# Expert dispatch: token indices for the routed slots and the bounds-checked row gathers that use them

A Trainium2 kernel in raw Bass, reviewed for correctness before it was run.

## The reference

~~~python
import math
import jax, jax.numpy as jnp
from jax import lax
import numpy as np
D_MODEL = 1024
BATCH = 1
SEQ = 1024
DEPTH = 2
F32 = jnp.float32
EPS = 1e-6
Q_BLOCK = 128
ROPE_THETA = 500000.0
ROT_FRACTION = 4
SSD_HEADS = 4
SSD_HEAD_DIM = 64
SSD_D_INNER = SSD_HEADS * SSD_HEAD_DIM
SSD_GROUPS = 2
SSD_STATE = 128
SSD_CONV = 4
SSD_CONV_DIM = SSD_D_INNER + 2 * SSD_GROUPS * SSD_STATE
SSD_CHUNK = 128
DSA_HEADS = 4
DSA_HEAD_DIM = 64
IDX_HEADS = 8
IDX_DIM = 64
IDX_TOPK_MAX = 256
MLA_HEADS = 4
MLA_Q_RANK = 256
MLA_KV_RANK = 128
MLA_NOPE = 64
MLA_ROPE = 32
MLA_V = 64
FOX_HEADS = 4
FOX_HEAD_DIM = 64
FOX_FORGET_BIAS_INIT = 2.0
MIX_WIDTH = SSD_D_INNER + DSA_HEADS * DSA_HEAD_DIM + MLA_HEADS * MLA_V + FOX_HEADS * FOX_HEAD_DIM
IN_SPLITS = (SSD_D_INNER, SSD_CONV_DIM, SSD_HEADS,
             DSA_HEADS * DSA_HEAD_DIM, DSA_HEAD_DIM, DSA_HEAD_DIM, IDX_HEADS * IDX_DIM, IDX_DIM, IDX_HEADS,
             MLA_Q_RANK, MLA_KV_RANK, MLA_ROPE,
             FOX_HEADS * FOX_HEAD_DIM, FOX_HEADS * FOX_HEAD_DIM, FOX_HEADS * FOX_HEAD_DIM, FOX_HEADS)
IN_COLS = sum(IN_SPLITS)
MOE_GROUPS = 4
MOE_EXPERTS_PER_GROUP = 8
MOE_EXPERTS = MOE_GROUPS * MOE_EXPERTS_PER_GROUP
MOE_TOPK = 2
MOE_FF = 256
MOE_BLOCK = 128
kernel_name = 'hybrid_ssd_dsa_mla_fox_hmoe'
def rmsnorm(x, g):
    xf = x.astype(F32)
    y = xf * lax.rsqrt(jnp.mean(xf * xf, axis=-1, keepdims=True) + EPS) * g.astype(F32)
    return y.astype(x.dtype)
def rope(x, positions, rot_dim):
    half = rot_dim // 2
    inv = ROPE_THETA ** (-jnp.arange(half, dtype=F32) / half)
    ang = positions.astype(F32)[..., None] * inv
    cos = jnp.cos(ang)[:, :, None, :]
    sin = jnp.sin(ang)[:, :, None, :]
    xr = x[..., :rot_dim].astype(F32)
    x1, x2 = xr[..., :half], xr[..., half:]
    rot = jnp.concatenate([x1 * cos - x2 * sin, x2 * cos + x1 * sin], axis=-1).astype(x.dtype)
    return jnp.concatenate([rot, x[..., rot_dim:]], axis=-1)
def split_points():
    pts, acc = [], 0
    for w in IN_SPLITS[:-1]:
        acc += w
        pts.append(acc)
    return pts
def ssd_scan(xh, dt, a, bh, ch):
    b, s, h, p = xh.shape
    n = bh.shape[-1]
    c = s // SSD_CHUNK
    xh = xh.astype(F32).reshape(b, c, SSD_CHUNK, h, p)
    bh = bh.astype(F32).reshape(b, c, SSD_CHUNK, h, n)
    ch = ch.astype(F32).reshape(b, c, SSD_CHUNK, h, n)
    dt = dt.reshape(b, c, SSD_CHUNK, h)
    a_cs = jnp.cumsum(jnp.moveaxis(dt * a, -1, 1), axis=-1)
    tri = jnp.tril(jnp.ones((SSD_CHUNK, SSD_CHUNK), dtype=bool))
    seg = jnp.exp(jnp.where(tri, a_cs[..., :, None] - a_cs[..., None, :], -jnp.inf))
    xdt = xh * dt[..., None]
    y_diag = jnp.einsum('bcqhn,bckhn,bhcqk,bckhp->bcqhp', ch, bh, seg, xdt)
    decay_to_end = jnp.exp(a_cs[..., -1:] - a_cs)
    chunk_states = jnp.einsum('bckhn,bhck,bckhp->cbhpn', bh, decay_to_end, xdt)
    chunk_decay = jnp.moveaxis(jnp.exp(a_cs[..., -1]), -1, 0)
    def step(state, inp):
        st, dec = inp
        return state * dec[..., None, None] + st, state
    _, prev = lax.scan(step, jnp.zeros((b, h, p, n), F32), (chunk_states, chunk_decay))
    y_off = jnp.einsum('bcqhn,cbhpn,bhcq->bcqhp', ch, prev, jnp.exp(a_cs))
    return (y_diag + y_off).reshape(b, s, h, p)
def ssd_mixer(z, xbc, dt_raw, conv_w, conv_b, dt_bias, a_log, d_skip, norm_w):
    b, s, _ = z.shape
    xbc = lax.conv_general_dilated(xbc, conv_w[:, None, :].astype(xbc.dtype), window_strides=(1,),
                                   padding=[(SSD_CONV - 1, 0)], dimension_numbers=('NWC', 'WIO', 'NWC'),
                                   feature_group_count=SSD_CONV_DIM) + conv_b
    xbc = jax.nn.silu(xbc)
    xs = xbc[..., :SSD_D_INNER]
    bm = xbc[..., SSD_D_INNER:SSD_D_INNER + SSD_GROUPS * SSD_STATE]
    cm = xbc[..., SSD_D_INNER + SSD_GROUPS * SSD_STATE:]
    rep = SSD_HEADS // SSD_GROUPS
    xh = xs.reshape(b, s, SSD_HEADS, SSD_HEAD_DIM)
    bh = jnp.repeat(bm.reshape(b, s, SSD_GROUPS, SSD_STATE), rep, axis=2)
    ch = jnp.repeat(cm.reshape(b, s, SSD_GROUPS, SSD_STATE), rep, axis=2)
    dt = jax.nn.softplus(dt_raw.astype(F32) + dt_bias.astype(F32))
    a = -jnp.exp(a_log.astype(F32))
    y = ssd_scan(xh, dt, a, bh, ch) + d_skip.astype(F32)[:, None] * xh.astype(F32)
    y = y.reshape(b, s, SSD_D_INNER)
    return rmsnorm(y * jax.nn.silu(z.astype(F32)), norm_w)
def blocked_causal_attention(q, k, v, fcum=None):
    b, s, h, dq = q.shape
    dv = v.shape[-1]
    scale = dq ** -0.5
    k_pos = jnp.arange(s)
    f_t = None if fcum is None else jnp.moveaxis(fcum, 1, 2)
    def one(i):
        start = i * Q_BLOCK
        q_blk = lax.dynamic_slice_in_dim(q, start, Q_BLOCK, axis=1)
        logits = jnp.einsum('bqhd,bkhd->bhqk', q_blk, k).astype(F32) * scale
        if f_t is not None:
            f_q = lax.dynamic_slice_in_dim(f_t, start, Q_BLOCK, axis=2)
            logits = logits + f_q[..., :, None] - f_t[:, :, None, :]
        q_pos = start + jnp.arange(Q_BLOCK)
        mask = k_pos[None, :] <= q_pos[:, None]
        p = jax.nn.softmax(jnp.where(mask, logits, -jnp.inf), axis=-1)
        return jnp.einsum('bhqk,bkhd->bqhd', p.astype(v.dtype), v)
    out = lax.map(one, jnp.arange(s // Q_BLOCK))
    return jnp.moveaxis(out, 0, 1).reshape(b, s, h * dv)
def dsa_mixer(q, k, v, q_idx, k_idx, w_idx, positions, n_sel):
    b, s, _ = q.shape
    q = rope(q.reshape(b, s, DSA_HEADS, DSA_HEAD_DIM), positions, DSA_HEAD_DIM // ROT_FRACTION)
    k = rope(k[:, :, None, :], positions, DSA_HEAD_DIM // ROT_FRACTION)[:, :, 0]
    q_idx = rope(q_idx.reshape(b, s, IDX_HEADS, IDX_DIM), positions, IDX_DIM // ROT_FRACTION)
    k_idx = rope(k_idx[:, :, None, :], positions, IDX_DIM // ROT_FRACTION)[:, :, 0]
    w_idx = w_idx.astype(F32) * (IDX_HEADS * IDX_DIM) ** -0.5
    scale = DSA_HEAD_DIM ** -0.5
    k_pos = jnp.arange(s)
    bidx = jnp.arange(b)[:, None, None]
    def one(i):
        start = i * Q_BLOCK
        q_blk = lax.dynamic_slice_in_dim(q, start, Q_BLOCK, axis=1)
        qi_blk = lax.dynamic_slice_in_dim(q_idx, start, Q_BLOCK, axis=1)
        wi_blk = lax.dynamic_slice_in_dim(w_idx, start, Q_BLOCK, axis=1)
        q_pos = start + jnp.arange(Q_BLOCK)
        rel = jax.nn.relu(jnp.einsum('bqjd,bkd->bqjk', qi_blk, k_idx).astype(F32))
        score = jnp.einsum('bqjk,bqj->bqk', rel, wi_blk)
        score = jnp.where((k_pos[None, :] <= q_pos[:, None])[None], score, -jnp.inf)
        _, sel = lax.top_k(score, n_sel)
        k_sel = k[bidx, sel]
        v_sel = v[bidx, sel]
        logits = jnp.einsum('bqhd,bqnd->bhqn', q_blk, k_sel).astype(F32) * scale
        valid = (sel <= q_pos[None, :, None])[:, None]
        p = jax.nn.softmax(jnp.where(valid, logits, -jnp.inf), axis=-1)
        return jnp.einsum('bhqn,bqnd->bqhd', p.astype(v.dtype), v_sel)
    out = lax.map(one, jnp.arange(s // Q_BLOCK))
    return jnp.moveaxis(out, 0, 1).reshape(b, s, DSA_HEADS * DSA_HEAD_DIM)
def mla_mixer(c_q, c_kv, k_rope, positions, q_norm, w_uq, kv_norm, w_ukv):
    b, s, _ = c_q.shape
    qf = (rmsnorm(c_q, q_norm) @ w_uq).reshape(b, s, MLA_HEADS, MLA_NOPE + MLA_ROPE)
    kvf = (rmsnorm(c_kv, kv_norm) @ w_ukv).reshape(b, s, MLA_HEADS, MLA_NOPE + MLA_V)
    q_pe = rope(qf[..., MLA_NOPE:], positions, MLA_ROPE)
    k_pe = rope(k_rope[:, :, None, :], positions, MLA_ROPE)
    q = jnp.concatenate([qf[..., :MLA_NOPE], q_pe], axis=-1)
    k = jnp.concatenate([kvf[..., :MLA_NOPE], jnp.broadcast_to(k_pe, (b, s, MLA_HEADS, MLA_ROPE))], axis=-1)
    v = kvf[..., MLA_NOPE:]
    return blocked_causal_attention(q, k, v)
def fox_mixer(q, k, v, f_raw, f_bias):
    b, s, _ = q.shape
    shp = (b, s, FOX_HEADS, FOX_HEAD_DIM)
    log_f = jax.nn.log_sigmoid(f_raw.astype(F32) + f_bias.astype(F32))
    fcum = jnp.cumsum(log_f, axis=1)
    return blocked_causal_attention(q.reshape(shp), k.reshape(shp), v.reshape(shp), fcum)
def hier_moe(h, w_rg, b_rg, w_re, b_re, w_gate, w_up, w_down):
    t, d = h.shape
    g_prob = jax.nn.softmax((h @ w_rg + b_rg).astype(F32), axis=-1)
    g_p, g_idx = lax.top_k(g_prob, 1)
    e_logits = (h @ w_re + b_re).astype(F32).reshape(t, MOE_GROUPS, MOE_EXPERTS_PER_GROUP)
    e_in = jnp.take_along_axis(e_logits, g_idx[:, :, None], axis=1)[:, 0]
    e_top, e_loc = lax.top_k(e_in, MOE_TOPK)
    e_w = jax.nn.softmax(e_top, axis=-1) * g_p
    e_id = g_idx * MOE_EXPERTS_PER_GROUP + e_loc
    n_assign = t * MOE_TOPK
    flat_e = e_id.reshape(-1)
    flat_tok = jnp.repeat(jnp.arange(t, dtype=jnp.int32), MOE_TOPK)
    flat_w = e_w.reshape(-1)
    order = jnp.argsort(flat_e)
    se, stok, sw = flat_e[order], flat_tok[order], flat_w[order]
    counts = jnp.bincount(flat_e, length=MOE_EXPERTS)
    starts = jnp.cumsum(counts) - counts
    pcounts = ((counts + MOE_BLOCK - 1) // MOE_BLOCK) * MOE_BLOCK
    pends = jnp.cumsum(pcounts)
    pstarts = pends - pcounts
    dest = pstarts[se] + (jnp.arange(n_assign) - starts[se])
    n_slots = n_assign + MOE_EXPERTS * MOE_BLOCK
    n_slots = ((n_slots + MOE_BLOCK - 1) // MOE_BLOCK) * MOE_BLOCK
    slot_tok = jnp.zeros((n_slots,), jnp.int32).at[dest].set(stok)
    slot_w = jnp.zeros((n_slots,), F32).at[dest].set(sw)
    n_blocks = n_slots // MOE_BLOCK
    block_e = jnp.minimum(jnp.searchsorted(pends, jnp.arange(n_blocks) * MOE_BLOCK, side='right'), MOE_EXPERTS - 1)
    xs = h[slot_tok].reshape(n_blocks, MOE_BLOCK, d)
    def expert_block(args):
        xb, e = args
        return (jax.nn.silu(xb @ w_gate[e]) * (xb @ w_up[e])) @ w_down[e]
    ys = lax.map(expert_block, (xs, block_e)).reshape(n_slots, d)
    return jax.ops.segment_sum(ys * slot_w[:, None].astype(ys.dtype), slot_tok, num_segments=t)
def setup_inputs(seed: int = 0) -> dict:
    key = jax.random.key(seed)
    ks = jax.random.split(key, 28)
    L, D = DEPTH, D_MODEL
    def nrm(k, shape, scale):
        return jax.random.normal(k, shape, F32) * scale
    x = jax.random.normal(ks[0], (BATCH, SEQ, D), F32)
    positions = jnp.broadcast_to(jnp.arange(SEQ, dtype=jnp.int32), (BATCH, SEQ))
    norm_mix = 1.0 + nrm(ks[1], (L, D), 0.02)
    w_in = nrm(ks[2], (L, D, IN_COLS), D ** -0.5)
    ssd_conv_w = nrm(ks[3], (L, SSD_CONV, SSD_CONV_DIM), SSD_CONV ** -0.5)
    ssd_conv_b = nrm(ks[4], (L, SSD_CONV_DIM), 0.02)
    dt0 = jnp.exp(jax.random.uniform(ks[5], (L, SSD_HEADS), F32, math.log(1e-3), math.log(1e-1)))
    ssd_dt_bias = dt0 + jnp.log(-jnp.expm1(-dt0))
    ssd_a_log = jnp.log(jax.random.uniform(ks[6], (L, SSD_HEADS), F32, 1.0, 16.0))
    ssd_d = 1.0 + nrm(ks[7], (L, SSD_HEADS), 0.1)
    ssd_norm = 1.0 + nrm(ks[8], (L, SSD_D_INNER), 0.02)
    mla_q_norm = 1.0 + nrm(ks[9], (L, MLA_Q_RANK), 0.02)
    mla_w_uq = nrm(ks[10], (L, MLA_Q_RANK, MLA_HEADS * (MLA_NOPE + MLA_ROPE)), MLA_Q_RANK ** -0.5)
    mla_kv_norm = 1.0 + nrm(ks[11], (L, MLA_KV_RANK), 0.02)
    mla_w_ukv = nrm(ks[12], (L, MLA_KV_RANK, MLA_HEADS * (MLA_NOPE + MLA_V)), MLA_KV_RANK ** -0.5)
    fox_f_bias = FOX_FORGET_BIAS_INIT + nrm(ks[13], (L, FOX_HEADS), 0.1)
    w_out = nrm(ks[14], (L, MIX_WIDTH, D), 0.5 * MIX_WIDTH ** -0.5)
    norm_ffn = 1.0 + nrm(ks[15], (L, D), 0.02)
    router_group_w = nrm(ks[16], (L, D, MOE_GROUPS), D ** -0.5)
    router_group_b = nrm(ks[17], (L, MOE_GROUPS), 0.01)
    router_expert_w = nrm(ks[18], (L, D, MOE_EXPERTS), D ** -0.5)
    router_expert_b = nrm(ks[19], (L, MOE_EXPERTS), 0.01)
    expert_w_gate = nrm(ks[20], (L, MOE_EXPERTS, D, MOE_FF), D ** -0.5)
    expert_w_up = nrm(ks[21], (L, MOE_EXPERTS, D, MOE_FF), D ** -0.5)
    expert_w_down = nrm(ks[22], (L, MOE_EXPERTS, MOE_FF, D), MOE_FF ** -0.5)
    final_norm = 1.0 + nrm(ks[23], (D,), 0.02)
    return {'x': x, 'positions': positions, 'norm_mix': norm_mix, 'w_in': w_in,
            'ssd_conv_w': ssd_conv_w, 'ssd_conv_b': ssd_conv_b, 'ssd_dt_bias': ssd_dt_bias,
            'ssd_a_log': ssd_a_log, 'ssd_d': ssd_d, 'ssd_norm': ssd_norm,
            'mla_q_norm': mla_q_norm, 'mla_w_uq': mla_w_uq, 'mla_kv_norm': mla_kv_norm, 'mla_w_ukv': mla_w_ukv,
            'fox_f_bias': fox_f_bias, 'w_out': w_out, 'norm_ffn': norm_ffn,
            'router_group_w': router_group_w, 'router_group_b': router_group_b,
            'router_expert_w': router_expert_w, 'router_expert_b': router_expert_b,
            'expert_w_gate': expert_w_gate, 'expert_w_up': expert_w_up, 'expert_w_down': expert_w_down,
            'final_norm': final_norm}
def reference(x, positions, norm_mix, w_in, ssd_conv_w, ssd_conv_b, ssd_dt_bias, ssd_a_log, ssd_d, ssd_norm,
              mla_q_norm, mla_w_uq, mla_kv_norm, mla_w_ukv, fox_f_bias, w_out, norm_ffn,
              router_group_w, router_group_b, router_expert_w, router_expert_b,
              expert_w_gate, expert_w_up, expert_w_down, final_norm):
    b, s, _ = x.shape
    n_sel = min(IDX_TOPK_MAX, s // 4)
    pts = split_points()
    for l in range(DEPTH):
        h = rmsnorm(x, norm_mix[l])
        proj = h @ w_in[l]
        (ssd_z, ssd_xbc, ssd_dt, dsa_q, dsa_k, dsa_v, idx_q, idx_k, idx_w,
         mla_cq, mla_ckv, mla_kr, fox_q, fox_k, fox_v, fox_f) = jnp.split(proj, pts, axis=-1)
        y_ssd = ssd_mixer(ssd_z, ssd_xbc, ssd_dt, ssd_conv_w[l], ssd_conv_b[l], ssd_dt_bias[l],
                          ssd_a_log[l], ssd_d[l], ssd_norm[l])
        y_dsa = dsa_mixer(dsa_q, dsa_k, dsa_v, idx_q, idx_k, idx_w, positions, n_sel)
        y_mla = mla_mixer(mla_cq, mla_ckv, mla_kr, positions, mla_q_norm[l], mla_w_uq[l], mla_kv_norm[l], mla_w_ukv[l])
        y_fox = fox_mixer(fox_q, fox_k, fox_v, fox_f, fox_f_bias[l])
        heads = jnp.concatenate([y_ssd.astype(x.dtype), y_dsa.astype(x.dtype),
                                 y_mla.astype(x.dtype), y_fox.astype(x.dtype)], axis=-1)
        x = x + heads @ w_out[l]
        h2 = rmsnorm(x, norm_ffn[l]).reshape(b * s, D_MODEL)
        y_ffn = hier_moe(h2, router_group_w[l], router_group_b[l], router_expert_w[l], router_expert_b[l],
                         expert_w_gate[l], expert_w_up[l], expert_w_down[l])
        x = x + y_ffn.reshape(b, s, D_MODEL).astype(x.dtype)
    return rmsnorm(x, final_norm)
_drawn_inputs = setup_inputs
def setup_inputs(seed=0):
    import zlib
    import numpy as np
    out = dict(_drawn_inputs(seed))
    spreads = {}
    factors = {'mla_q_norm': 5.86,
     'mla_kv_norm': 4.741,
     'fox_f_bias': 2.667,
     'router_group_b': 3.258,
     'final_norm': 2.909}
    for name, (base, spread) in spreads.items():
        noise = np.random.default_rng([zlib.crc32(name.encode()), seed]).standard_normal(out[name].shape)
        drawn = base * np.exp(spread * noise) if base else spread * noise
        out[name] = __import__('jax').numpy.asarray(drawn.astype(out[name].dtype))
    for name, factor in factors.items():
        out[name] = (out[name] * factor).astype(out[name].dtype)
    return out
~~~

## The kernel before

This version passed the check below.

Parts that the change does not touch are left out, as marked.

~~~python
from contextlib import ExitStack
import numpy as np
import concourse.bass as bass
from concourse import mybir
F32 = mybir.dt.float32
I32 = mybir.dt.int32
BF16 = mybir.dt.bfloat16
F16 = mybir.dt.float16
ALU = mybir.AluOpType
ACT = mybir.ActivationFunctionType
AX_X = mybir.AxisListType.X
P = 128
EPS = 1e-6
NEG = -1e30
DEPTH, SEQ, D = 2, 1024, 1024
T = SEQ // P
K = D // P
HALF = 512
NH, HD = 4, 64
CONV, CONV_DIM = 4, 768
CB = CONV_DIM // P
IDX_HEADS = 8
TOPK = 256
Q_RANK, KV_RANK, NOPE, ROPE_D = 256, 128, 64, 32
DQ = NOPE + ROPE_D
GROUPS, PER_GROUP, FF = 4, 8, 256
EXPERTS = GROUPS * PER_GROUP
N_ASSIGN = 2 * SEQ
OVER = N_ASSIGN // P - 1
NW = 4
QUADS = EXPERTS // NW
SINGLES = EXPERTS // 2
HALF_P = P // 2
QUAD_UNITS = 3
QUAD_SINGLES = QUAD_UNITS - 1
UNITS = QUADS * QUAD_UNITS
BLOCKS = UNITS + OVER
SLOT_ROWS = BLOCKS + 1
THETA = 500000.0
COLS = dict(z=(0, 256), xbc=(256, 1024), dt=(1024, 1028), dsa=(1028, 1412), idxq=(1412, 1924),
# ... lines 41 to 56 left out
def trunk(nc, x_in, positions, norm_mix, w_in, conv_w, conv_b, dt_bias, a_log, ssd_d, ssd_norm,
# ... lines 58 to 61 left out
    with ctx:
        def sb(name, shape, dt=F32):
            return ctx.enter_context(nc.sbuf_tensor(name, shape, dt))
        X = sb("residual", [P, T, D])
        HT = sb("normed_cols", [P, K, SEQ])
        YT = sb("heads_cols", [P, K, SEQ])
        WR = sb("w_ring", [P, 2, K, HALF])
        G = sb("group_arena", [P, 17024])
# ... lines 70 to 109 left out
        PS = [ctx.enter_context(nc.psum_tensor(f"bank{i}", [P, 2 * HALF], F32)) for i in range(4)]
# ... lines 111 to 113 left out
        def sem(name):
            s = ctx.enter_context(nc.semaphore(name))
            layer_sems.append(s)
            return s
        layer_done = ctx.enter_context(nc.semaphore("layer_done"))
        wait_carrier = ctx.enter_context(nc.semaphore("wait_carrier"))
        layer_go = ctx.enter_context(nc.semaphore("layer_go"))
        pos_in = ctx.enter_context(nc.semaphore("pos_in"))
        gains_in = ctx.enter_context(nc.semaphore("gains_in"))
        x_in_sem = [ctx.enter_context(nc.semaphore(f"x_in{i}")) for i in range(T // 2)]
        out_stored = ctx.enter_context(nc.semaphore("out_stored"))
        first_w = ctx.enter_context(nc.semaphore("first_w"))
        setup_dma2 = ctx.enter_context(nc.semaphore("setup_dma2"))
        setup_zero = ctx.enter_context(nc.semaphore("setup_zero"))
        setup_done = ctx.enter_context(nc.semaphore("setup_done"))
        setup_pool = ctx.enter_context(nc.semaphore("setup_pool"))
        setup_vec = ctx.enter_context(nc.semaphore("setup_vec"))
        setup_ang = ctx.enter_context(nc.semaphore("setup_ang"))
# ... lines 132 to 238 left out
        CHUNKS = [
# ... lines 240 to 248 left out
        SSD_CHUNKS, DSA_CHUNKS, LATER_CHUNKS = (0, 1, 2), (3, 4), (5, 6, 7)
        OUT_CHUNK = len(CHUNKS)
# ... lines 251 to 254 left out
        CONV_ORDER = (4, 5, 0, 1, 2, 3)
        PHASE = {name: i for i, name in enumerate(("ssd_proj", "dsa_proj", "dsa", "mla_proj",
                                                   "fox", "experts"))}
        N_STAGED = 3 * T
        FIRST_USES = 4
# ... lines 260 to 272 left out
        z = g(0, T, 256)
        raw = g(2048, CB, SEQ + 3)
        xc = YT[:, 2:8, :]
        dt_rows = g(12320, T, NH)
# ... lines 277 to 294 left out
        vD = g(16384, T, HD)
        qTd = g(12288, 2, SEQ)
        kTd = g(14336, SEQ)
        kTd_odd = g(15360, SEQ)
        qTi = g(0, 4, SEQ)
        kTi = g(15360, SEQ)
        WIDE, NARROW = (T - 1, T - 2, T - 3), range(2, T - 3)
        SLOTS = [(t, pair) for t in reversed(range(2, T)) for pair in range(IDX_HEADS // 2)]
        IDX_UNITS = [(t, pair, c0, min(c0 + HALF, (t + 1) * P)) for t, pair in SLOTS for c0 in range(0, (t + 1) * P, HALF)]
        LATER_STEPS = [1 if t == T - 1 else 2 for t, _ in SLOTS]
        WIDEST_SLOTS = [slot for slot in range(5, len(SLOTS)) if slot != 22]
        LATER_ROUNDS = [2, 3, 5, 7, 9, 12, 14, 16, 18, 20, 22] + list(range(24, 31))
        WIDEST_ROUNDS = [n for n in range(24) if n not in LATER_ROUNDS]
        flipped = {T - 3: g(10176, (T - 2) * P), T - 2: YT[:, 6, 0:(T - 1) * P], T - 1: YT[:, 7, :]}
        junk = {}
        at, junk_at = 8640, 10944
        for t in NARROW:
            flipped[t] = g(at, (t + 1) * P)
            junk[t] = g(junk_at, (t + 1) * P // 2, dt=BF16)
            at += (t + 1) * P
            junk_at += (t + 1) * P // 2
        wide_junk = g(10944, HALF, dt=BF16)
        sign_junk = g(11712, HALF, dt=BF16)
        SIGN_SCALE = float(2 ** 24)
        pick_sign = g(8640, SEQ).bitcast(F16).rearrange("p (a n) -> p a n", a=2)
        pick_tie, pick_rank = g(9664, SEQ // 2).bitcast(F16), g(9664 + SEQ // 2, SEQ // 2).bitcast(F16)
        kdup = YT[:, 4:6, :].rearrange("p a (t n) -> p a t n", t=T)
        wI = g(4096, T, 8)
# ... lines 323 to 325 left out
        ATT_DSA = (YT[:, 4:6, :], YT[:, 6:8, :], g(11712, 2, 256))
        S_OFF = {}
# ... lines 328 to 338 left out
        ATT_MLA = (g(11392, 2, SEQ), g(13440, 2, SEQ), g(15488, 2, 256))
        qTm = g(0, NH, SEQ)
        kTm = g(4096, NH, SEQ)
        vM = g(8192, T, NH, HD)
        q_rows = g(10240, 2, NH * DQ)
# ... lines 344 to 354 left out
        ATT_FOX = ATT_MLA
# ... lines 356 to 360 left out
        KINDS = {
            "dsa": dict(q=lambda h, t: qTd[:, h // 2, t * P:(t + 1) * P],
                        k=lambda h, a, b: (kTd, kTd_odd)[h % 2][:, a:b],
                        v=lambda h, b: vD[:, b, :], at=ATT_DSA, out=2),
            "mla": dict(q=lambda h, t: qTm[0:DQ, h, t * P:(t + 1) * P], k=lambda h, a, b: kTm[0:DQ, h, a:b],
                        v=lambda h, b: vM[:, b, h, :], at=ATT_MLA, out=4),
            "fox": dict(q=lambda h, t: qA[0:66, h, t * P:(t + 1) * P], k=lambda h, a, b: kA[0:66, h, a:b],
                        v=lambda h, b: fox_v[b // 4][:, b % 4, h, :], at=ATT_FOX, out=6),
        }
        SMALL = HALF // P
        TILES_BEFORE = {"dsa": 0, "mla": T}
# ... lines 372 to 383 left out
        def stats(tile, h, n, field):
            at = NH * (tile % 2) + h
            return st_[:, at:at + n, field]
        RL = g(0, T, 36)
        rw = g(288, K, 36)
# ... lines 389 to 400 left out
        dest_i = g(16616, 2, T, dt=I32)
        idx_i = g(16640, SLOT_ROWS, dt=I32)
        normed = g(4096, T, D)
        row_hot = g(12288, T * P, dt=F16).rearrange("p (k n t) -> p k n t", k=2, n=P)
        row_of_slot = g(13312, T * P // 2, dt=F16).rearrange("p (n t) -> p n t", n=P)
        blk_of_slot = g(13824, T * SLOT_ROWS // 2, dt=F16).rearrange("p (n t) -> p n t", n=SLOT_ROWS)
        blk_hot = g(14336, T * SLOT_ROWS, dt=F16).rearrange("p (k n t) -> p k n t", k=2, n=SLOT_ROWS)
        slot_at = g(15104, 2 * T, dt=F16).rearrange("p (a b) -> p a b", a=2)
        slot_at_i = g(15136, 2, 2 * T, dt=I32)
        more_i = g(15168, EXPERTS, dt=I32)
        iota_low = g(15200, EXPERTS)
        tok_h = g(15264, T // 2, dt=F16)
        key_bias = g(15296, EXPERTS)
        minus_h = g(15328, P // 2, dt=BF16)
        expert_h = g(15392, P // 2, dt=BF16)
        key_row = g(15456, EXPERTS, parts=EXPERTS)
        key_junk = g(15488, EXPERTS, parts=EXPERTS)
        key_col, rank_col, base_tmp, base_col, low_col = (g(15520 + i, 1, parts=EXPERTS) for i in range(5))
        base_diag, low_diag, at_rank = (g(15528 + 16 * i, EXPERTS // 2, dt=BF16, parts=EXPERTS) for i in range(3))
        order_i = g(16760, EXPERTS, dt=I32)
        ROUTED = ((0, 4), (4, 6), (6, T))
        WAIT_CHOICE, WAIT_ORDER, WAIT_TABLES, WAIT_ROWS = 14, 9, 24, 28
        Wgu = [buf.rearrange("p a b -> p (a b)").rearrange("p (g k n) -> p g k n", g=2, k=K)
               for buf in (WR[:, 0, :, :], WR[:, 1, :, :], HT[:, 0:4, :], HT[:, 4:8, :])]
        Wd = [YT[:, 2 * i:2 * i + 2, :] for i in range(NW)]
        over_f = g(16700, OVER + 1)
        over_i = g(16720, OVER + 1, dt=I32)
        idx_cur = g(16740, 1, dt=I32)
        xg = g(4096, QUAD_UNITS, D)
        xgT = g(7168, QUAD_UNITS * K, P).rearrange("p (s k) n -> p s k n", s=QUAD_UNITS)
        yb = g(10240, QUAD_UNITS, D)
        sg = g(13312, QUAD_UNITS, FF)
        av = g(14080, QUAD_UNITS, FF)
        aT = g(14848, QUAD_UNITS * 2, P).rearrange("p (s k) n -> p s k n", s=QUAD_UNITS)
        UNIT_W = ((0,), (1,), (2, 3))
        def gu_bank(s):
            return bank((2, 3, 5)[s])
        def unit_block(q, i):
            return QUAD_SINGLES * q + i if i < QUAD_SINGLES else SINGLES + q
        back = [(g(0, T // 2, D)[:, t, :] if t < T // 2 else g(12288, T // 2, D)[:, t - T // 2, :], YT[:, t, :])
                for t in range(T)]
        @block.sync
        def _(sp):
            with nc.allow_non_contiguous_dma(reason="1024 positions, once"):
                sp.dma_start(pos_i, positions.rearrange("b (t p) -> p (b t)", p=P)).then_inc(pos_in, 16)
            sp.dma_start(gain[:, :], norm_mix[0, :].unsqueeze(0).to_broadcast([P, D])).then_inc(gain_in, 16)
            for i in range(T // 2):
                sp.dma_start(X[:, 2 * i:2 * i + 2, :],
                             x_in[0, 2 * i * P:(2 * i + 2) * P, :].rearrange("(t p) d -> p t d", p=P)).then_inc(x_in_sem[i], 16)
            def load_first(l):
# ... lines 451 to 457 left out
            sp.dma_start(ys_dram[UNITS * P:, :].rearrange("(a p) d -> p a d", p=P),
                         YT[:, 0:1, :].to_broadcast([P, SLOT_ROWS - UNITS, D])).then_inc(setup_dma2, 16)
            layer_end(sp, -1)
            with sp.Fori(0, DEPTH) as l:
                def load_chunk(c):
                    if c >= 2:
                        sp.wait_ge(w_used, c - 1)
                    at = 0
                    spans = CHUNKS[c][0] if c < OUT_CHUNK else [((c - OUT_CHUNK) * HALF, (c - OUT_CHUNK + 1) * HALF)]
                    src = w_in if c < OUT_CHUNK else w_out
                    for a, b in spans:
                        sp.dma_start(WR[:, c % 2, :, at:at + b - a],
                                     src[l, :, a:b].rearrange("(k p) n -> p k n", p=P)).then_inc(w_loaded[c % 2], 16)
                        at += b - a
                sp.dma_start(prow[0:24, :], conv_w[l].rearrange("i (c p) -> (i c) p", p=P)).then_inc(params_in, 16)
                sp.dma_start(prow[24:30, :], conv_b[l].rearrange("(c p) -> c p", p=P)).then_inc(params_in, 16)
# ... lines 474 to 538 left out
                def chosen_expert(rank):
                    return sp.value_load(order_i[0:1, bass.ds(rank, 1)], min_val=0, max_val=EXPERTS - 1)
                sp.wait_ge(order_ready, 1)
                first_pair = [chosen_expert(SINGLES + i) for i in range(2)]
                load_gu(first_pair[0], 2)
                load_dn(first_pair[0], 2)
                for s in range(2):
                    sp.wait_ge(xg_in[s], 16)
                load_gu(first_pair[1], 3)
                load_dn(first_pair[1], 3)
                def store_y(u, block, s):
                    sp.wait_ge(y_lo, u + 1)
                    settled(sp, y_hi, u + 1)
                    sp.dma_start(ys_dram[bass.ds(block * P, P), :], yb[:, s, :]).then_inc(y_out[s], 16)
                with sp.Fori(0, QUADS - 1) as quad:
                    for i, ws in enumerate(UNIT_W):
# ... lines 555 to 567 left out
                with sp.Fori(0, OVER) as j:
                    with sp.If(n_over > j):
                        u = j + UNITS
                        which = sp.value_load(over_i[0:1, bass.ds(j + 1, 1)], min_val=0, max_val=EXPERTS - 1)
                        settled(sp, gu_done, u)
                        load_gu(which, 0)
# ... lines 574 to 589 left out
        def _(pool):
# ... lines 591 to 610 left out
            chain(pool.iota(iota[:, :], pattern=[[1, P]], base=0, channel_multiplier=0,
                            allow_small_or_imprecise_dtypes=True))
            chain(pool.iota(tok[:, :], pattern=[[P, T]], base=0, channel_multiplier=1,
                            allow_small_or_imprecise_dtypes=True))
            chain(pool.iota(bits[:, :], pattern=[[1, 31]], base=0, channel_multiplier=0))
# ... lines 616 to 618 left out
            with pool.Fori(0, DEPTH) as l:
# ... lines 620 to 626 left out
                    pool.wait_ge(trial_counted, 31 - b)
                    chain(pool.tensor_scalar(hit, count, limit, cand, ALU.is_ge, ALU.mult))
                    chain(pool.tensor_scalar(cur, cur, hit, None, ALU.max))
                    if b == 12:
                        pool.wait_ge(lg_taken, len(IDX_UNITS))
                        chain(pool.memset(kTd_odd[0:HD, :], 0.0))
                    if b == 9:
                        chain(pool.tensor_copy(kTd_odd[HD:2 * HD, :], kTd[HD:2 * HD, :]))
                    if b == 6:
                        pool.memset(kTd[HD:2 * HD, :], 0.0).then_inc(keys_split, 1)
                        pool.wait_ge(keys_split, 1)
                pool.sem_inc(search_done, 1)
                pool.wait_ge(h2_out, 16 * T)
                pool.wait_ge(idx_ready, 1)
                for u in range(UNITS):
                    s = u % QUAD_UNITS
                    at = unit_block(u // QUAD_UNITS, s)
                    if u >= QUAD_UNITS:
                        pool.wait_ge(x_turned, u - QUAD_UNITS + 1)
                    pool.indirect_dma_start(
                        out=xg[:, s, :], out_offset=None, in_=h2_dram,
                        in_offset=bass.IndirectOffsetOnAxis(ap=idx_i[:, at:at + 1], axis=0)).then_inc(xg_in[s], 16)
                pool.wait_ge(idx_ready, 2)
                n_over = pool.value_load(over_i[0:1, 0:1], min_val=0, max_val=OVER)
                with pool.Fori(0, OVER) as j:
                    with pool.If(n_over > j):
                        u = j + UNITS
                        pool.wait_ge(x_turned, u)
                        pool.tensor_copy(idx_cur, idx_i[:, bass.ds(u, 1)]).then_inc(over_idx, 1)
                        settled(pool, over_idx, j + 1)
                        pool.indirect_dma_start(
                            out=xg[:, 0, :], out_offset=None, in_=h2_dram,
                            in_offset=bass.IndirectOffsetOnAxis(ap=idx_cur, axis=0)).then_inc(xg_in[0], 16)
                        settled(pool, y_out[0], (j + (QUADS + 1)) * 16)
                for s in range(QUAD_UNITS):
                    pool.wait_ge(y_out[s], 16 * QUADS)
                for t in range(T):
                    for k in range(2):
                        pool.indirect_dma_start(
                            out=back[t][k], out_offset=None, in_=ys_dram,
                            in_offset=bass.IndirectOffsetOnAxis(ap=dest_i[:, k, t:t + 1], axis=0)
                        ).then_inc(back_in[t], 16)
                for t in range(T):
                    pool.wait_ge(back_in[t], 32)
                nums = sorted(s.num for s in layer_sems)
                pool.dma_reset(range(nums[0], nums[-1] + 1))
                layer_end(pool, l)
        @block.tensor
        def _(pe):
            tr = Ring()
            def turn(pieces, wait=None):
                r = tr.next()
                if r >= 2:
                    pe.wait_ge(tr_taken[r % 2], r // 2)
# ... lines 681 to 685 left out
            def use_product(out, c, use, part, steps=range(K)):
                kind, _, at, width = use
                for k in steps:
                    w = WR[:, c % 2, k, at:at + width]
                    if kind == "row":
                        m = pe.matmul(out[:, 0:width], HT[:, k, part * P:(part + 1) * P], w,
# ... lines 692 to 713 left out
            with pe.Fori(0, DEPTH) as l:
# ... lines 715 to 732 left out
                def attend(*kinds, extra=None):
                    p, pT, _ = KINDS[kinds[0]]["at"]
                    units = attention_units(kinds)
                    turned, first_o = {}, och.n
                    och.n += len(units)
                    def logits(u):
# ... lines 739 to 748 left out
                        for i, h in enumerate(heads):
                            L = PS[n % 2][:, i * HALF:]
                            for c0 in range(0, (t + 1) * P, HALF):
# ... lines 752 to 756 left out
                                if by_choice:
                                    m = pe.matmul(L[:, c0:c1], ident_neg[:, :], dropped(t)[:, c0:c1], start=False, stop=True)
                                if diagonal:
                                    m = pe.matmul(L[:, t * P:(t + 1) * P], ident_h[:, :], masks_h[:, 0, :],
                                                  start=False, stop=True)
                        m.then_inc(lg_ready, 1)
                    def turn_p(u):
# ... lines 764 to 770 left out
                    def pair_values(both):
                        kind, t, _, tile = units[both[0][0]]
                        pair = both[0][2] // 2
                        O = bank(6 + tile % 2)
# ... lines 775 to 779 left out
                        for b in range(t + 1):
                            for i, (u, of_unit, h) in enumerate(both):
                                at = (of_unit * (t + 1) + b) * P
                                pe.matmul(O[i * HD:(i + 1) * HD, pair * P:(pair + 1) * P], KINDS[kind]["v"](h, b),
                                          pT[:, u % 2, at:at + P], start=(b == 0), stop=(b == t))
                        pe.wait_ge(sums_inverted, 2 * tile + pair + 1)
                        m = pe.transpose(O[:, 256 + pair * P:256 + (pair + 1) * P],
# ... lines 787 to 799 left out
                def forget_sums(t, h):
                    if (t, h) == (4, 0):
# ... lines 802 to 804 left out
                        sums = bank(4 + r % 2)[:, 0:T * NH]
                        pe.matmul(sums, up_to[:, :], forget[:, 0, :], start=True, stop=False)
                        for b in range(T - 1):
                            later = T - 1 - b
                            m = pe.matmul(sums[:, (b + 1) * NH:].rearrange("p (t h) -> p t h", t=later), ones[:, :],
                                          f_rows[:, b:b + 1, :].to_broadcast([P, later, NH]), start=False, stop=b == T - 2)
                        m.then_inc(tr_ready, 1)
                    if (t, h) == (4, 2):
# ... lines 813 to 1058 left out
                def turn_x_lo(u, s, n):
                    pe.wait_ge(xg_in[s], n * 16)
                    wait_later(pe, x_lo, u)
                    for k in range(4):
# ... lines 1063 to 1103 left out
                turn_x_hi(0, 0)
                def quad_of(q, first=False, last=False):
                    for i, ws in enumerate(UNIT_W):
                        u, nx, before_ = q * QUAD_UNITS + i, (i + 1) % QUAD_UNITS, (i - 1) % QUAD_UNITS
# ... lines 1108 to 1140 left out
        def _(act):
# ... lines 1142 to 1182 left out
            with act.Fori(0, DEPTH) as l:
# ... lines 1184 to 1451 left out
                take_x(0, 0)
                def quad_of(q, first=False, last=False):
                    for i in range(QUAD_UNITS):
                        u, nx, before_ = q * QUAD_UNITS + i, (i + 1) % QUAD_UNITS, (i - 1) % QUAD_UNITS
# ... lines 1456 to 1482 left out
        def _(dve):
# ... lines 1484 to 1545 left out
            with dve.Fori(0, DEPTH) as l:
# ... lines 1547 to 1714 left out
                def score(u):
                    t, pair, c0, c1 = IDX_UNITS[u]
                    n = lg.next()
                    at, w = (n % 2) * HALF, c1 - c0
                    s = scores[:, S_OFF[t] + c0:S_OFF[t] + c1]
                    dve.wait_ge(rel_ready, n + 1)
                    for i in range(2):
                        j = 2 * pair + i
                        if j == 0:
                            ins = dve.tensor_scalar(s, rel[:, i, at:at + w], wI[:, t, j:j + 1], None, ALU.mult)
                        else:
                            if i == 0:
                                dve.wait_ge(rel_taken, n)
                            ins = dve.scalar_tensor_tensor(s, rel[:, i, at:at + w], wI[:, t, j:j + 1], s, ALU.mult, ALU.add)
                        if i == 0:
                            chain(ins)
# ... lines 1731 to 1746 left out
                def search_count(t):
                    cols = slice(t - 2, t - 1)
                    count, sign, want, cur, cand, hit = (thr[:, i, cols] for i in range(6))
                    counts(range(t, t + 1), row_of, lambda t: 0.0)
                    chain(dve.tensor_scalar(hit, count, float(TOPK), None, ALU.is_ge))
                    chain(dve.tensor_scalar(sign, hit, 2.0, -1.0, ALU.mult, ALU.add))
                    chain(dve.tensor_scalar(want, tok[:, t:t + 1], float(2 - TOPK), None, ALU.add))
                    chain(dve.tensor_scalar(cand, want, -1.0, float(TOPK), ALU.mult, ALU.add))
                    chain(dve.tensor_tensor(cand, cand, hit, ALU.mult))
                    chain(dve.tensor_tensor(want, want, cand, ALU.add))
                def search_flip(t):
# ... lines 1758 to 1763 left out
                    if t in WIDE:
                        chain(dve.tensor_copy(real_want[:, cols], want))
                        chain(dve.tensor_scalar(want, want, 2.0, float(-1 - (t + 1) * P), ALU.mult, ALU.add))
                    if t == WIDE[0]:
                        dve.sem_inc(search_ready, 1)
# ... lines 1769 to 1782 left out
                def wide_end():
# ... lines 1784 to 1789 left out
                    take_trial(cols)
                    chain(dve.scalar_tensor_tensor(cur, cur, float(2.0 ** -126), cur, ALU.is_ge, ALU.mult))
                for u, (t, pair, _, c1) in enumerate(IDX_UNITS):
                    score(u)
# ... lines 1794 to 1807 left out
                def pick(t, part):
# ... lines 1809 to 1816 left out
                    if part == 2:
                        chain(dve.tensor_tensor(left, rank[:, w - 1:w], excess, ALU.subtract))
                        chain(dve.tensor_scalar(left, left, 0.5, float(TOPK - w // 2), ALU.mult, ALU.add))
                    if part == 3:
                        dve.scalar_tensor_tensor(dropped(t), rank, left, sgn, ALU.is_gt, ALU.is_gt).then_inc(mask_ready, 1)
# ... lines 1822 to 1878 left out
                    take(copy_to(qTm[0:DQ, :, t * P:(t + 1) * P], rows=DQ, scale=DQ ** -0.5))
                    take(copy_to(kTm[0:DQ, :, t * P:(t + 1) * P], rows=DQ))
                for t in range(T):
                    dve.wait_ge(proj_taken, n_proj + 2 * (t + 1))
                    qv = q_rows[:, t % 2, :].rearrange("p (a h w) -> p a h w", a=1, h=NH)[:, :, :, NOPE:]
                    rotate(qv, cosT[:, t:t + 1, 8:24], sinT[:, t:t + 1, 8:24], 16, rtmp)
                    kv = k_rows[t % 2].rearrange("p (h w) -> p h w", h=NH)[:, :, NOPE:]
                    chain(dve.tensor_copy(kv, rope_keys[:, t:t + 1, :].to_broadcast([P, NH, ROPE_D])))
                    dve.sem_inc(roped, 1)
                    if t >= 1:
                        take_q_k(t - 1)
                take_q_k(T - 1)
                barrier(dve, PHASE["mla_proj"])
                attend("mla", "fox")
                barrier(dve, PHASE["fox"])
                chain(dve.tensor_scalar(iota_low, iota_e, -1000.0, None, ALU.add))
                chain(dve.tensor_scalar(key_bias, iota_e, -1.0, float(EXPERTS - 1), ALU.mult, ALU.add))
                for e in range(QUAD_SINGLES):
                    chain(dve.memset(key_bias[:, e:e + 1], float(2 ** (17 - e))))
                chain(dve.memset(minus_h, -1.0))
                chain(dve.tensor_copy(expert_h, tok[:, 0:1].to_broadcast([P, P])))
                chain(dve.tensor_copy(tok_h, tok[:, :]))
                chain(dve.tensor_copy(row_of_slot, iota[:, :].unsqueeze(2).to_broadcast([P, P, T])))
                chain(dve.tensor_copy(blk_of_slot, iota[:, 0:SLOT_ROWS].unsqueeze(2).to_broadcast([P, SLOT_ROWS, T])))
                gm, gi, gp, m1, m2, w2, i1, i2, d1, d2, t8 = (sm[:, i, :] for i in (0, 1, 2, 3, 4, 5, 6, 7, 8, 9, 10))
                def choose(i):
                    a, b = ROUTED[i]
                    n = b - a
                    dve.wait_ge(p2v, 2 + i)
                    chain(dve.tensor_tensor(RL[:, a:b, :], bank(6)[:, a * 36:b * 36].rearrange("p (t e) -> p t e", t=n),
                                            rbias[:, :].unsqueeze(1).to_broadcast([P, n, 36]), ALU.add))
                    gl, el = RL[:, a:b, 0:GROUPS], RL[:, a:b, GROUPS:]
                    tmp, other = cande[:, a:b, :], cande2[:, a:b, :]
                    def first_max(vals, w, m, idx, onehot, tmp):
                        chain(dve.tensor_reduce(m, vals, AX_X, ALU.max))
                        chain(dve.tensor_tensor(tmp, vals, m.unsqueeze(2).to_broadcast([P, n, w]), ALU.is_equal))
                        chain(dve.scalar_tensor_tensor(tmp, tmp, -1000.0, iota_e[:, 0:w].unsqueeze(1).to_broadcast([P, n, w]),
                                                       ALU.mult, ALU.add))
                        chain(dve.tensor_reduce(idx, tmp, AX_X, ALU.min))
                        chain(dve.tensor_tensor(onehot, iota_low[:, 0:w].unsqueeze(1).to_broadcast([P, n, w]),
                                                idx.unsqueeze(2).to_broadcast([P, n, w]), ALU.is_equal))
                    ghot = other[:, :, 0:GROUPS]
                    first_max(gl, GROUPS, gm[:, a:b], gi[:, a:b], ghot, tmp[:, :, 0:GROUPS])
# ... lines 1922 to 1952 left out
                held = bank(3)[0:EXPERTS, 0:EXPERTS]
                chain(dve.scalar_tensor_tensor(key_row, held, float(EXPERTS), key_bias[0:EXPERTS, :], ALU.mult, ALU.add))
                chain(dve.scalar_tensor_tensor(key_junk, key_row, 1.0, ident[0:EXPERTS, 0:EXPERTS], ALU.mult, ALU.mult,
                                               accum_out=key_col))
                chain(dve.tensor_scalar(key_junk, key_row, key_col, 0.0, ALU.is_gt, ALU.add, accum_out=rank_col))
                chain(dve.tensor_scalar(base_tmp, rank_col, float(HALF_P), float(SINGLES * HALF_P), ALU.mult, ALU.add))
                chain(dve.scalar_tensor_tensor(base_col, rank_col, float(P), base_tmp, ALU.mult, ALU.min))
                chain(dve.tensor_scalar(low_col, rank_col, float(SINGLES), float(HALF_P), ALU.is_ge, ALU.mult))
                chain(dve.tensor_scalar(base_diag, ident_h[0:EXPERTS, 0:EXPERTS], base_col, None, ALU.mult))
                chain(dve.tensor_scalar(low_diag, ident_h[0:EXPERTS, 0:EXPERTS], low_col, None, ALU.mult))
# ... lines 1963 to 1971 left out
                FIRST_OVER = UNITS - 1
                chain(dve.tensor_scalar(more_i, raised, 1.0, -1.0, ALU.max, ALU.add))
                chain(dve.tensor_scalar(more_i, more_i, int(np.log2(P)), None, ALU.logical_shift_right))
                chain(dve.tensor_copy(base[:, :], more_i))
                chain(dve.tensor_tensor_scan(obase[:, :], ones[:, 0:EXPERTS], base[:, :], float(FIRST_OVER), ALU.mult, ALU.add))
                chain(dve.tensor_tensor(base[:, :], obase[:, :], base[:, :], ALU.subtract))
                chain(dve.scalar_tensor_tensor(base[:, :], base[:, :], float(P), to_low, ALU.mult, ALU.add))
                chain(dve.scalar_tensor_tensor(cande[:, :, :], past_cap, float(P), base[:, :].unsqueeze(1).to_broadcast([P, T, EXPERTS]),
                                               ALU.is_ge, ALU.mult))
                chain(dve.tensor_tensor(rank[:, :, :], cande[:, :, :], placed, ALU.add))
                chosen_at = g(2080, 2 * T * EXPERTS).rearrange("p (k t e) -> p k t e", k=2, t=T)
                chain(dve.tensor_tensor(chosen_at, g(832, 2 * T * EXPERTS).rearrange("p (k t e) -> p k t e", k=2, t=T),
                                        rank[:, :, :].unsqueeze(1).to_broadcast([P, 2, T, EXPERTS]), ALU.mult))
                chain(dve.tensor_reduce(sm[:, 8:10, :], chosen_at, AX_X, ALU.add))
                chain(dve.tensor_copy(dest_i[:, :, :], sm[:, 8:10, :]))
                at_i = dest_i.rearrange("p k t -> p (k t)")
                chain(dve.tensor_scalar(slot_at_i[:, 0, :], at_i, P - 1, None, ALU.bitwise_and))
                chain(dve.tensor_scalar(slot_at_i[:, 1, :], at_i, int(np.log2(P)), None, ALU.logical_shift_right))
                chain(dve.tensor_copy(slot_at, slot_at_i))
                for k in range(2):
                    ks = slice(k * T, (k + 1) * T)
                    chain(dve.tensor_tensor(blk_hot[:, k, :, :], blk_of_slot, slot_at[:, 1:2, ks].to_broadcast([P, SLOT_ROWS, T]),
                                            ALU.is_equal))
                    chain(dve.tensor_tensor(blk_hot[:, k, :, :], blk_hot[:, k, :, :],
                                            tok_h.unsqueeze(1).to_broadcast([P, SLOT_ROWS, T]), ALU.mult))
                    chain(dve.tensor_tensor(row_hot[:, k, :, :], row_of_slot, slot_at[:, 0:1, ks].to_broadcast([P, P, T]),
                                            ALU.is_equal))
                    dve.sem_inc(v2p, 1)
                dve.wait_ge(p2v, 7)
                chain(dve.tensor_copy(idx_i, bank(2)[:, 0:SLOT_ROWS]))
                dve.sem_inc(idx_ready, 1)
                chain(dve.tensor_scalar(over_f[:, 0:1], obase[:, EXPERTS - 1:EXPERTS], float(-FIRST_OVER), None, ALU.add))
                past = g(12288, OVER, EXPERTS)
                chain(dve.tensor_tensor(past, obase[:, :].unsqueeze(1).to_broadcast([P, OVER, EXPERTS]),
                                        iota[:, FIRST_OVER:FIRST_OVER + OVER].unsqueeze(2).to_broadcast([P, OVER, EXPERTS]), ALU.is_le))
                chain(dve.tensor_reduce(over_f[:, 1:OVER + 1], past, AX_X, ALU.add))
                chain(dve.tensor_scalar(over_f[:, :], over_f[:, :], float(EXPERTS - 1), None, ALU.min))
                chain(dve.tensor_copy(over_i[:, :], over_f[:, :]))
                dve.sem_inc(idx_ready, 1)
                dve.wait_ge(a2v, 5)
                chain(dve.tensor_reduce(gp, msk[:, :, 0:GROUPS], AX_X, ALU.add))
                chain(dve.tensor_scalar(t8, w2, 1.0, None, ALU.add))
                chain(dve.tensor_tensor(gp, gp, t8, ALU.mult))
                chain(dve.reciprocal(wts[:, 0, :], gp))
                chain(dve.tensor_tensor(wts[:, 1, :], wts[:, 0, :], w2, ALU.mult))
                def take_x(u, s):
                    dve.wait_ge(x_turned, u + 1)
                    dve.tensor_copy(xgT[:, s, 4:8, :], bank(1).rearrange("p (k n) -> p k n", k=4)).then_inc(x_hi, 1)
                def gated(u, s):
                    dve.wait_ge(gate_done, u + 1)
                    dve.tensor_tensor(av[:, s, :], sg[:, s, :], gu_bank(s)[:, FF:2 * FF], ALU.mult).then_inc(act_done, 1)
# ... lines 2023 to 2029 left out
                take_x(0, 0)
                def quad_of(q, first=False, last=False):
                    for i in range(QUAD_UNITS):
                        u, nx, before_ = q * QUAD_UNITS + i, (i + 1) % QUAD_UNITS, (i - 1) % QUAD_UNITS
# ... lines 2034 to 2068 left out
_INS = ['x', 'positions', 'norm_mix', 'w_in', 'ssd_conv_w', 'ssd_conv_b', 'ssd_dt_bias', 'ssd_a_log', 'ssd_d',
# ... lines 2070 to 2072 left out
def kernel(**inputs):
    import concourse.bacc as bacc
    from concourse.bass_utils import run_bass_kernel_spmd
    nc = bacc.Bacc("TRN2", target_bir_lowering=False, num_devices=1)
    arrays, args = {}, []
    for name in _INS:
        a = np.ascontiguousarray(inputs[name])
        arrays[f"in_{name}"] = a
        args.append(nc.dram_tensor(f"in_{name}", a.shape, mybir.dt.from_np(a.dtype), kind="ExternalInput").ap())
    out = nc.dram_tensor("out_x", (1, SEQ, D), F32, kind="ExternalOutput").ap()
    h2 = nc.dram_tensor("h2_rows", (SEQ, D), F32, kind="Internal").ap()
    ys = nc.dram_tensor("expert_rows", (SLOT_ROWS * P, D), F32, kind="Internal").ap()
    mla = nc.dram_tensor("latent_rows", (SEQ, Q_RANK + KV_RANK + ROPE_D), F32, kind="Internal").ap()
    fox_qk = nc.dram_tensor("forgetting_q_k", (2 * NH * HD, SEQ), F32, kind="Internal").ap()
    fox_v = nc.dram_tensor("forgetting_v", (SEQ, NH * HD), F32, kind="Internal").ap()
    gains = nc.dram_tensor("norm_gains", (DEPTH + 1, D), F32, kind="Internal").ap()
    fox_cum = nc.dram_tensor("forgetting_sums", (2, NH, SEQ), F32, kind="Internal").ap()
# ... lines 2090 to 2093 left out
~~~

## The change

Each expert unit gathers 128 rows of `h2_dram` by index, and many of its slots hold no token. The change marks those slots so that the gather moves nothing for them. Token numbers go through the one-hot product raised by one, so zero means an empty slot. An empty slot then gets an index far past `SEQ - 1`, and the gathers drop it through `bounds_check=SEQ - 1, oob_is_err=False`.

~~~diff
--- before.py
+++ after.py
@@ -425,8 +425,9 @@
         Wd = [YT[:, 2 * i:2 * i + 2, :] for i in range(NW)]
         over_f = g(16700, OVER + 1)
         over_i = g(16720, OVER + 1, dt=I32)
         idx_cur = g(16740, 1, dt=I32)
+        no_token = g(16928, SLOT_ROWS)
         xg = g(4096, QUAD_UNITS, D)
         xgT = g(7168, QUAD_UNITS * K, P).rearrange("p (s k) n -> p s k n", s=QUAD_UNITS)
         yb = g(10240, QUAD_UNITS, D)
         sg = g(13312, QUAD_UNITS, FF)
@@ -644,9 +645,10 @@
                     if u >= QUAD_UNITS:
                         pool.wait_ge(x_turned, u - QUAD_UNITS + 1)
                     pool.indirect_dma_start(
                         out=xg[:, s, :], out_offset=None, in_=h2_dram,
-                        in_offset=bass.IndirectOffsetOnAxis(ap=idx_i[:, at:at + 1], axis=0)).then_inc(xg_in[s], 16)
+                        in_offset=bass.IndirectOffsetOnAxis(ap=idx_i[:, at:at + 1], axis=0),
+                        bounds_check=SEQ - 1, oob_is_err=False).then_inc(xg_in[s], 16)
                 pool.wait_ge(idx_ready, 2)
                 n_over = pool.value_load(over_i[0:1, 0:1], min_val=0, max_val=OVER)
                 with pool.Fori(0, OVER) as j:
                     with pool.If(n_over > j):
@@ -655,9 +657,10 @@
                         pool.tensor_copy(idx_cur, idx_i[:, bass.ds(u, 1)]).then_inc(over_idx, 1)
                         settled(pool, over_idx, j + 1)
                         pool.indirect_dma_start(
                             out=xg[:, 0, :], out_offset=None, in_=h2_dram,
-                            in_offset=bass.IndirectOffsetOnAxis(ap=idx_cur, axis=0)).then_inc(xg_in[0], 16)
+                            in_offset=bass.IndirectOffsetOnAxis(ap=idx_cur, axis=0),
+                            bounds_check=SEQ - 1, oob_is_err=False).then_inc(xg_in[0], 16)
                         settled(pool, y_out[0], (j + (QUADS + 1)) * 16)
                 for s in range(QUAD_UNITS):
                     pool.wait_ge(y_out[s], 16 * QUADS)
                 for t in range(T):
@@ -1896,9 +1899,9 @@
                 for e in range(QUAD_SINGLES):
                     chain(dve.memset(key_bias[:, e:e + 1], float(2 ** (17 - e))))
                 chain(dve.memset(minus_h, -1.0))
                 chain(dve.tensor_copy(expert_h, tok[:, 0:1].to_broadcast([P, P])))
-                chain(dve.tensor_copy(tok_h, tok[:, :]))
+                chain(dve.tensor_scalar(tok_h, tok[:, :], 1.0, None, ALU.add))
                 chain(dve.tensor_copy(row_of_slot, iota[:, :].unsqueeze(2).to_broadcast([P, P, T])))
                 chain(dve.tensor_copy(blk_of_slot, iota[:, 0:SLOT_ROWS].unsqueeze(2).to_broadcast([P, SLOT_ROWS, T])))
                 gm, gi, gp, m1, m2, w2, i1, i2, d1, d2, t8 = (sm[:, i, :] for i in (0, 1, 2, 3, 4, 5, 6, 7, 8, 9, 10))
                 def choose(i):
@@ -1997,9 +2000,11 @@
                     chain(dve.tensor_tensor(row_hot[:, k, :, :], row_of_slot, slot_at[:, 0:1, ks].to_broadcast([P, P, T]),
                                             ALU.is_equal))
                     dve.sem_inc(v2p, 1)
                 dve.wait_ge(p2v, 7)
-                chain(dve.tensor_copy(idx_i, bank(2)[:, 0:SLOT_ROWS]))
+                after_token = bank(2)[:, 0:SLOT_ROWS]
+                chain(dve.tensor_scalar(no_token, after_token, 0.5, float(2 ** 20), ALU.is_lt, ALU.mult))
+                chain(dve.scalar_tensor_tensor(idx_i, after_token, -1.0, no_token, ALU.add, ALU.add))
                 dve.sem_inc(idx_ready, 1)
                 chain(dve.tensor_scalar(over_f[:, 0:1], obase[:, EXPERTS - 1:EXPERTS], float(-FIRST_OVER), None, ALU.add))
                 past = g(12288, OVER, EXPERTS)
                 chain(dve.tensor_tensor(past, obase[:, :].unsqueeze(1).to_broadcast([P, OVER, EXPERTS]),
~~~

## The check

The check is the build for the chip, then a run in the instruction-level simulator with its race detector on. The run must end, and the outputs must be finite and agree with the reference within bounds. The ways it can end:

A. it passes
B. a data race: two accesses to the same memory (SBUF, PSUM or DRAM) that nothing orders, a PSUM bank conflict among them
C. a semaphore race: a wait that different increments can meet, or an increment or clear that is not ordered with a wait and can change what the wait sees
D. deadlock or hang: instructions wait on each other for ever, whether the build finds the cycle, the simulator stops, or the run times out
E. NaN or inf turns up in an output or on the way
F. wrong values: finite, but they differ from the reference by more than the check allows
G. a read of memory that was never written or still holds another tile's data, or an access out of bounds
H. the build refuses the kernel: no space, an operand or instruction that the hardware rules do not allow, or a check of the builder such as low-precision accumulation
I. the chip stops the program with an error

## The review, before the run

**Skipped rows of `xg` (highest risk).** Formerly an empty slot fetched row 0. Now its row of `xg` keeps what was there, and PE still transposes all 128 rows.
- `xg = g(4096, QUAD_UNITS, D)` covers 4096..7168. `normed = g(4096, T, D)` covers 4096..12288.
- The three `xg` slots therefore lie on `normed` tiles 0, 1 and 2, which are float32 like `xg`. The first three gathers come after `pool.wait_ge(h2_out, 16 * T)`, so those tiles have been written and stored.
- Later units and the overflow loop find rows of an earlier unit or of `normed`. Every stale row is thus a finite normalized token row, and the same holds in layer 1.
- This assumes that no hidden line writes other data into 4096..7168 between the store and the gather.

**Do stale rows leak?** A slot's row becomes one column of `xgT` and one row of `yb`, so it never mixes with another slot. The results land in `ys_dram` rows that no `dest_i` names. A real token row through another expert is of ordinary size, so the activation has no reason to overflow.

**Index arithmetic.**
- `tok_h` now holds 1..1024, exact in fp16. Each slot has at most one assignment, so the product in `bank(2)` is 0 or token + 1.
- Empty: `0 < 0.5` gives 2^20, and 0 - 1 + 2^20 = 1048575, exact in fp32.
- Occupied: `no_token` is 0 and the index is token, 0..1023. The bound `SEQ - 1` is inclusive in that use, so token 1023 survives.
- 1048575 rows of 4096 bytes is 2^32 - 4096, which still fits in unsigned 32 bits should an address be formed before the check.
- The visible reader of `tok_h` is the `blk_hot` multiply. Both gathers that read `idx_i` received the bound, including the one through `idx_cur`.

**`no_token` placement.** SLOT_ROWS = 24 + 15 + 1 = 40, so it spans 16928..16968 of an arena of 17024. The visible neighbours end sooner: `idx_i` at 16680, `over_f` at 16715 or 16716, `over_i` near 16736, `order_i` at 16792. The arena views in lines 389 to 400 are not shown. A live view there is the chief unseen hazard. Data that only DVE uses and has finished with would do no harm.

**PSUM bank 2.** Two DVE instructions now read it instead of one, both after `dve.wait_ge(p2v, 7)` and both in `chain`. `idx_ready` rises after them. PE's gate products into `gu_bank(0)` = bank 2 need gathered rows, hence `xg_in` after `idx_ready`. Each new instruction has one PSUM tensor input, within the limit of the Trainium skill's "PSUM — Partial Sum Buffer" page. `idx_i` and `no_token` are written in SBUF.

**DVE ordering.** `no_token` is written and then read by the next instruction. `chain` wraps both, as it wraps every dependent pair around them.

**Semaphores.** No increment or wait is added outside `chain`. Each gather still signals `xg_in[s]` by 16. This relies on a DMA with dropped rows still completing with its full increment; a DMA counts completion per engine rather than per row, so no change is expected. `idx_ready` still reaches 1 and then 2, and `x_turned` still guards slot reuse.

**Races.** Stale reads by PE follow the normed writer through `h2_out`, Pool and `xg_in`. Gather writes are a subset of the former ones, under the same waits.

**Build.** The bound is a constant on 24 unrolled gathers and one in the loop. If each costs a Pool register, bacc's allocation has to reuse them.

**Least trust:** the dependence of `xg` on old contents of the arena, then the unseen neighbours of 16928.

Chances: A 82%, B 3%, C 1%, D 2%, E 3%, F 3%, G 2%, H 3%, I 1%.

Forecast: A.

## The result

The version passed the check. It also gave the right result on a Trainium2 chip.

## Which parts matter

Each of these was run through the same check:

- the change without its part at lines 659 to 659 (from `in_offset=bass.IndirectOffsetOnAxis(ap=idx_cur, axis=0)).then_inc(xg_i`) of the kernel before: passed the check

## Why

The version passed, and it gave the right result on a chip. The change has three risky places: the rows a gather now skips, the index arithmetic, and the completion count.

**Skipped rows are exercised.** The 24 unrolled units hold 24 × 128 = 3072 slots, and `N_ASSIGN` is 2048. At least 1024 slots are therefore empty in each layer, so the bound on the first gather drops rows in every run.

**What a skipped row holds.** `xg = g(4096, QUAD_UNITS, D)` spans 4096 to 7168. `normed = g(4096, T, D)` puts its tiles 0, 1 and 2 on exactly those bytes, with the same dtype. Pool waits at `pool.wait_ge(h2_out, 16 * T)` before the first gather. As far as the printed lines show, a skipped row in the first three units thus holds a finite normalized token, and later units find an earlier unit's row or the same remains.

A small slip here would be moving `xg` to arena space that nothing had written. The simulator fills such memory with NaN, and PE turns all 128 rows. That variant was not run.

**Why stale rows do no harm.** PE turns each slot into its own column of `xgT`, and its result is one row of `yb`. The way back reads only the rows that `dest_i` names, through the gathers into `back[t][k]`. An empty slot's row is not among them.

**The index.** `tok_h` now holds 1 to 1024, all exact in fp16. An occupied slot yields token + 1, `no_token` is 0, and the stored index is the token. An empty slot yields 0 - 1 + 2^20 = 1048575, beyond the bound `SEQ - 1`. The VectorE page of the Trainium skill says that the engine works in fp32 and that integers are exact below 2^24, so both results are exact.

Leaving `tok_h` unraised would break this: token 0 would look empty, and every other token would fetch the row before its own. A bound of `SEQ - 2` would drop token 1023 and leave a stale row in its place. Neither was run.

**Order and counts.** Both reads of `bank(2)` follow `dve.wait_ge(p2v, 7)`. The two instructions are linked by `chain`, and `dve.sem_inc(idx_ready, 1)` follows them. Every gather still signals `xg_in[s]` by 16. The passing runs show that dropped rows do not hold that count back, for otherwise PE would wait for ever at `pe.wait_ge(xg_in[s], n * 16)`.

**The overflow gather.** Without the bound on the gather through `idx_cur`, the check still passed. Two accounts fit: `n_over` is 0 on the checked inputs, so the body is never entered; or it is entered with no empty slot. The second looks less likely, because it needs overflow counts that fill whole blocks of 128. No run tells them apart. That bound is needed by the index rule, since an empty overflow slot also gets 1048575, but its effect is not shown.

**What else is open.** The first bound, the raised `tok_h` and the two new DVE instructions were not left out one at a time. The place of `no_token` at 16928 to 16968 stays clear of every arena view printed above. The pass shows that any overlap with an omitted view does no harm on these inputs.

## On a chip

The chip gave the right result, so its gathers completed with out-of-range indices among their rows, and whatever the chip did for those rows harmed no row that is read back on the inputs of that run. This rests on the reported run alone, since nothing shown describes the chip's bounds check. Whether the overflow gather with an empty slot ran on the chip is not shown.

## The review in hindsight

The forecast was right. The step that decided it was placing `xg` on `normed` tiles 0 to 2 and naming the wait on `h2_out` that makes those bytes finite before the first gather. The second was keeping each slot to its own column of `xgT` and row of `yb`, which closes the leak into real tokens. The index arithmetic was worked with numbers and holds.

There is one real gap. The review did not ask how far the inputs exercise each of the two bounded gathers. It did not count that at least 1024 of the 3072 unrolled slots must be empty, nor that the overflow body runs only under `pool.If(n_over > j)`. Counting both would have shown that the first bound meets out-of-range indices in every run, while the second acts only if some expert overflows. The run with the second bound left out, which passed, agrees with that.

The line "Each slot has at most one assignment" was stated without quoting what makes it so. The passing result supports it on the checked inputs.

## What to carry to other kernels

When a gather is changed to skip rows, find what the skipped rows of its destination held before: name the last writer of those exact bytes and the wait that orders it. Then check that whatever is computed from them never reaches a row that is read back. Check that the marker and every valid index are exact in each dtype on the way. Count which guarded paths the inputs must take, because a passing run says little about a bound inside a conditional that may never be entered.
